# A change to a kernel

A Trainium2 kernel in raw Bass. Each change is traced through the code before it is run; then its result is given, and at the end why.

## The inputs

From the reference program:

~~~python
D_MODEL = 1024
BATCH = 1
SEQ = 256
DEPTH = 2
GRID_W = 64
CTX_LEN = 256
N_MOD = 9
D_FF = 2816
RMS_EPS = 1e-6
NEG_INF = -1e30
ROPE_THETA = 10000.0
N_MIX_GROUPS = 4
GROUP_W = D_MODEL // N_MIX_GROUPS
MIX_W = N_MIX_GROUPS * GROUP_W
MLA_HEADS = 4
MLA_NOPE = 64
MLA_ROPE = 32
MLA_V = GROUP_W // MLA_HEADS
MLA_Q_LORA = 256
MLA_KV_LORA = 128
MLA_QBLK = 128
NAT_HEADS = 4
NAT_HD = GROUP_W // NAT_HEADS
NAT_KR = 8
NAT_KC = 16
GDN_HEADS = 4
GDN_DK = 64
GDN_DV = GROUP_W // GDN_HEADS
GDN_CHUNK = 64
SSM_HEADS = 4
SSM_P = GROUP_W // SSM_HEADS
SSM_GROUPS = 2
SSM_STATE = 128
SSM_CHUNK = 128
CONV_K = 5
MLA_COLS = MLA_Q_LORA + MLA_KV_LORA + MLA_ROPE
NAT_COLS = 3 * GROUP_W
GDN_QK = GDN_HEADS * GDN_DK
GDN_QKV = 2 * GDN_QK + GDN_HEADS * GDN_DV
GDN_COLS = GDN_QKV + GROUP_W + 4 * GDN_HEADS
SSM_XBC = GROUP_W + 2 * SSM_GROUPS * SSM_STATE
SSM_COLS = GROUP_W + SSM_XBC + 2 * SSM_HEADS
IN_COLS = MLA_COLS + NAT_COLS + GDN_COLS + SSM_COLS
~~~

The reference program's inputs, by name, type and shape:

~~~text
x: float32 [1, 256, 1024]
c: float32 [1, 1024]
ctx: float32 [1, 256, 1024]
c_ctx: float32 [1024]
w_mod: float32 [2, 1024, 9216]
b_mod: float32 [2, 9216]
norm_g: float32 [2, 6, 1024]
ffn1_w1: float32 [2, 1024, 2816]
ffn1_w3: float32 [2, 1024, 2816]
ffn1_w2: float32 [2, 2816, 1024]
ffn2_w1: float32 [2, 1024, 2816]
ffn2_w3: float32 [2, 1024, 2816]
ffn2_w2: float32 [2, 2816, 1024]
w_in: float32 [2, 1024, 3256]
w_out: float32 [2, 1024, 1024]
mla_gq: float32 [2, 256]
mla_gkv: float32 [2, 128]
mla_wuq: float32 [2, 256, 384]
mla_wukv: float32 [2, 128, 512]
mla_gout: float32 [2, 256]
nat_rpb: float32 [2, 4, 15, 31]
nat_gout: float32 [2, 256]
gdn_conv_w: float32 [2, 5, 768]
gdn_a_log: float32 [2, 2, 4]
gdn_dt_bias: float32 [2, 2, 4]
gdn_gnorm: float32 [2, 64]
ssm_conv_w: float32 [2, 5, 768]
ssm_conv_b: float32 [2, 768]
ssm_a_log: float32 [2, 2, 4]
ssm_dt_bias: float32 [2, 2, 4]
ssm_d: float32 [2, 4]
ssm_gnorm: float32 [2, 256]
~~~

## The kernel

This version passes the check below. Parts that the changes do not touch are left out, as marked.

~~~python
from contextlib import ExitStack
import numpy as np
import concourse.bass as bass
from concourse import mybir
F32 = mybir.dt.float32
F32R = mybir.dt.float32r
ALU = mybir.AluOpType
ACT = mybir.ActivationFunctionType
AX = mybir.AxisListType.X
P = 128
RING = 4
SLOT = 8 * 272
# ... lines 13 to 23 left out
def constants(grid_w, window, theta, rope, lat):
# ... lines 25 to 40 left out
    first = np.clip(q - window // 2, 0, grid_w - window)
    c[:, C_NATM:C_NATM + grid_w] = np.where((k >= first) & (k < first + window), 0.0, NEG)
# ... lines 43 to 66 left out
def trunk(nc, out, consts, x, c, ctx, c_ctx, w_mod, b_mod, norm_g, ffn1_w1, ffn1_w3, ffn1_w2,
# ... lines 68 to 71 left out
    KC = D // P
    FF = ffn1_w1.shape[2]
    FB = FF // P
    LAT, CTX = x.shape[1], ctx.shape[1]
    T = LAT + CTX
    HALF = CTX
# ... lines 78 to 83 left out
    PARTS = 2
    HB = FB // PARTS
# ... lines 86 to 91 left out
    FFN_PIECES = [(f"{way}{part}", count) for part in range(PARTS) for way, count in (("up", HB), ("down", KC))]
# ... lines 93 to 130 left out
    with es:
# ... lines 132 to 148 left out
        scT = sb("scT", [P, 2 * KC + 32])
        mod_row = sb("mod_row", [P, 256])
        epsc = sb("epsc", [P, 2])
        std = sb("std", [P, 64])
        rst = sb("rst", [P, 64])
        gates = sb("gates", [P, 12, NT, 16])
        small = sb("small", [P, 64])
        mlaw = sb("mlaw", [P, 2 * 384 + 512])
        ps = [es.enter_context(nc.psum_tensor(f"bank{b}", [P, 512], F32)) for b in range(8)]
        sems = {}
        def sem(name):
            if name not in sems:
                sems[name] = es.enter_context(nc.semaphore(name))
            return sems[name]
        ident = cst[:, C_IDENT:C_IDENT + P]
        ones = cst[:, C_ONES:C_ONES + P]
        flip = cst[:, C_FLIP:C_FLIP + P]
        def tri(d):
            return cst[:, C_TRI + d * P:C_TRI + (d + 1) * P]
        def view(at, *shape, parts=slice(0, P)):
            n = int(np.prod(shape))
            v = arena[parts, at:at + n]
            if len(shape) == 1:
                return v
            names = "abcd"[:len(shape)]
            return v.rearrange(f"p ({' '.join(names)}) -> p {' '.join(names)}",
                               **{k: s for k, s in zip(names, shape)})
        def rounded(name, at, *shape):
            return nc.alloc_sbuf_tensor_at(name, [P, *shape], F32R, offset=arena_at + 4 * at)
# ... lines 178 to 183 stand in the diff
        silu_t = view(27648, 2, T)
        sq_in, u_in = view(8192, KC, T), view(0, KC, T)
        ul_spare = view(7680, T)
        root, inverse = view(28160, P), view(28288, P)
        yacc = view(28672, T)
        convT = view(0, 12, T)
        zgG = view(6144, NT, 272)
        zgS = view(7232, NT, 264)
        nqkT = view(8288, 4, T)
        natv = view(10336, NT, 256)
        cT = view(11360, 3, T)
        krT = view(12896, T)
        qksq = view(28288, 4, T)
        qk_root = view(28288, T)
        csq = view(28800, 3, T)
        croot = view(28288, 2, P)
        CIN = 4
        cin = view(13408, CIN, 2, 260)
        mqT = view(13408, NH, T)
        mkT = view(15456, NH, T)
        mlav = view(17504, NT, 256)
        natb = uT[:, 0:4, :].rearrange("p (i b) (h n) -> p i (b h) n", i=2, h=2)
        att_o = uT[:, 4:8, :]
        rope_t = uT[:, 4:6, :].rearrange("p b (h n) -> p (b h) n", h=2)
        dec = view(18528, 2, 2, NH * P)
        PROB = view(18528, T), view(19040, T), view(11360, T), view(11872, T)
# ... lines 210 to 249 left out
        wl_out, wh_out = rounded("wl_out", 16384, 1, 2048), rounded("wh_out", 18432, 1, 2048)
# ... lines 251 to 279 left out
            def link(ins):
                count[0] += 1
                ins.then_inc(s, 1)
                eng.wait_ge(s, count[0])
# ... lines 284 to 290 left out
        hh_ready, hl_ready = sem("hh_ready"), sem("hl_ready")
# ... lines 292 to 300 left out
        w1_done, silu_done, gated = sem("w1_done"), sem("silu_done"), sem("gated")
        y_mixed, y_copied, y_sq, y_summed, y_scaled = (
            sem("y_mixed"), sem("y_copied"), sem("y_sq"), sem("y_summed"), sem("y_scaled"))
# ... lines 304 to 339 left out
        Y_BANKS = (4, 7)
        Y_CREDIT, GATE_CREDIT = 2, 2
# ... lines 342 to 353 left out
        POST_BANK, PRE_BANK = 5, 4
# ... lines 355 to 383 left out
        def ysq_of(j):
            return silu_t[:, 0, :] if j == 1 else ul_spare
# ... lines 386 to 419 left out
        def _(sp):
# ... lines 421 to 436 left out
            def mod_pieces(place, first=0, last=None):
                if place not in MOD_PLAN:
                    return
                for g in range(MOD_FIRST[place] + first, MOD_FIRST[place] + (last or MOD_PLAN[place])):
                    mod_piece(g)
            def up_srcs(w1, w3, part):
                def srcs(p, n):
                    dst = ring[:, n % RING, 0:2048].rearrange("p (w k n) -> p w k n", w=2, k=KC)
                    return [(dst[:, i], w[:, :, p * P + part * HB * P:p * P + part * HB * P + P])
                            for i, w in enumerate((w1, w3))]
                return srcs
            def down_srcs(w2, part):
                def srcs(p, n):
                    dst = cols(n, HB, P)
                    return [(dst[:, a:b, :], w2[:, part * HB + a:part * HB + b, p * P:p * P + P])
                            for a, b in ((0, 6), (6, HB))]
# ... lines 453 to 514 left out
            for l in range(LAYERS):
# ... lines 516 to 542 left out
                mod_pieces(("mix", l), first=RING)
# ... lines 544 to 552 left out
        def _(pe):
# ... lines 554 to 577 left out
            def mod_product(g, bank, bank_free):
# ... lines 579 to 588 left out
                for k in range(KC):
                    at = slice(32 * (k % 4), 32 * (k % 4) + 32)
                    product = pe.matmul(bank[at, 256:512], scT[:, 2 * k:2 * k + 32], weights[:, k * 256:(k + 1) * 256],
                                        start=k < 4, stop=k >= 4)
                product.then_inc(mods_done, 1)
            def mod_work(first, last, banks=(6,)):
                def bank(g):
                    return ps[banks[(g - first) % len(banks)]]
                for g in range(first, last):
                    mod_product(g, bank(g), g if g == first else max(g - len(banks) + 1, first))
                    if g > first and len(banks) == 2:
# ... lines 600 to 610 left out
            def token_sums(bank, squares, hs, first, last):
                for i in tiles_of(hs):
                    done = pe.matmul(bank[32 * i:32 * i + 32, 0:P], ones[:, 0:32], squares[:, i * P:(i + 1) * P],
                                     start=first, stop=last)
                return done
            def start_sums():
                for m in range(KC):
                    pe.wait_ge(x_squared, m + 1)
                    done = token_sums(ps[PRE_BANK], squares_of(0)[:, m, :], (0, 1), m == 0, m == KC - 1)
                done.then_inc(sums_ready, 1)
            def prenorm(l, j, second=(None, None), third=(None, None)):
                hs = pre_halves(l, j)
                for m in range(KC):
                    pe.wait_ge(x_squared, 8 * (3 * l + j) + m + 1)
                    done = token_sums(ps[PRE_BANK], squares_of(j)[:, m, :], hs, m == 0, m == KC - 1)
                    if m == 2 and second[0] is not None:
                        mod_product(*second, second[0])
                    if m == 5 and second[0] is not None:
                        mod_turn(*second)
                done.then_inc(sums_ready, 1)
                if third[0] is not None:
                    mod_product(*third, third[0] - 1)
                spread(6 * l + 2 * j, ps[PRE_BANK], hs)
                if third[0] is not None:
                    mod_turn(*third)
            def postnorm(l, j, first):
                hs = post_halves(l, j)
                q = 3 * l + j
                if first[0] is not None:
                    mod_product(*first, first[0])
                pe.wait_ge(y_summed, (KC - 2) * (q + 1))
                token_sums(ps[POST_BANK], yacc, hs, True, False)
                pe.wait_ge(y_sq, KC * (q + 1))
                token_sums(ps[POST_BANK], ysq_of(j), hs, False, True).then_inc(sums_ready, 1)
                if first[0] is not None:
                    mod_turn(*first)
                spread(6 * l + 2 * j + 1, ps[POST_BANK], hs)
            def gap(l, j):
                first, second, third = gap_mods(l, j)
                postnorm(l, j, first)
                if after(l, j)[0] < LAYERS:
                    prenorm(*after(l, j), second, third)
            def split_product(bank, w_parts, x_parts, first, last):
                (w_hi, w_lo), (x_hi, x_lo) = w_parts, x_parts
# ... lines 655 to 660 stand in the diff
                        wait_low(pe, 0, 0, k)
                        for g in range(2):
                            ws = slice((g * KC + k) * P, (g * KC + k + 1) * P)
                            done = split_product(ps[g][:, :], (wh[:, 0, ws], wl[:, 0, ws]), (uh[:, k, :], ul[:, k, :]),
                                                 k == 0, k == KC - 1)
                            if k == KC - 1:
                                done.then_inc((w1_done, pieces_done)[g], 1)
                mod_work(4, 6, banks=(6, 7))
                blocks(0, 2)
                mod_work(6, 8, banks=(6, 7))
                blocks(2, 8)
            def ffn(l, f, hs):
                t0 = HALF * hs[0]
                i = 2 * l + f
                y0 = y_before(l, 2 * f)
                for part in range(PARTS):
                    g0 = FB * i + HB * part
                    for j, n in enumerate(PIECES[f"up{part}", l, f]):
                        b = SPLIT[n] % 2
                        pe.wait_ge(wl_ready, SPLIT[n] + 1)
                        pe.wait_ge(gated, g0 + j - 1 + GATE_CREDIT)
                        if (l, f, part, j) == (0, 0, 0, 0):
                            first_piece()
                            continue
                        fresh = part == 0 and j == 0
                        order = [(g, k) for k in range(KC) for g in range(2)] if fresh else [
                            (g, k) for g in range(2) for k in range(KC)]
                        for g, k in order:
# ... lines 689 to 696 stand in the diff
                            pe.wait_ge(params_in, 16 * PARAM_DMAS)
                            setup_params(1, ps[POST_BANK])
                        g = ffn_mod(l, f, part, j)
                        if g is not None:
                            pe.wait_ge(y_copied, y0 + KC * part + Y_CREDIT)
                            mod_product(g, ps[FFN_MOD_BANKS[j % 2]], g - 1 if j > 1 else g)
                        if j and ffn_mod(l, f, part, j - 1) is not None:
                            mod_turn(ffn_mod(l, f, part, j - 1), ps[FFN_MOD_BANKS[(j - 1) % 2]])
                    for j, n in enumerate(PIECES[f"down{part}", l, f]):
                        b = SPLIT[n] % 2
                        pe.wait_ge(wl_ready, SPLIT[n] + 1)
                        pe.wait_ge(y_copied, y0 + KC * part + j - 1 + Y_CREDIT)
                        for k in range(HB):
# ... lines 710 to 717 stand in the diff
                    kind, j, c0, w, dest = UNITS[n]
                    t0 = first_of(l, dest)
                    if gates_only(l, dest):
                        c0, w = 256, w - 256
                    bank, pw, b = ps[n % 4], IN_WIDTH[j], SPLIT[PIECES["in", l][j]] % 2
                    ws = slice(k * pw + c0, k * pw + c0 + w)
                    w_parts = wh_in[:, b, ws], wl_in[:, b, ws]
                    if kind == "fm":
                        return split_product(bank[0:w, t0:T], w_parts, (uTh[:, k, t0:T], ul_in[:, k, t0:T]),
                                             k == 0, k == KC - 1)
                    ts = slice(kind * P, (kind + 1) * P)
                    return split_product(bank[:, 0:w], (uTh[:, k, ts], ul_in[:, k, ts]), w_parts,
                                         k == 0, k == KC - 1)
                pe.wait_ge(wl_ready, SPLIT[PIECES["in", l][0]] + 1)
                for k in range(KC):
                    wait_low(pe, l, 1, k)
                    for n in range(2):
                        last = product(n, k)
                        if k == KC - 1:
                            unit_done(last, n)
                for n in range(2, NU):
                    j = UNITS[n][1]
                    if j != UNITS[n - 1][1]:
                        pe.wait_ge(wl_ready, SPLIT[PIECES["in", l][j]] + 1)
                    if n >= 4:
                        pe.wait_ge(proj_copied, NU * l + n - 3)
                    for k in range(KC):
                        last = product(n, k)
# ... lines 746 to 827 left out
            def mla_k(l, h):
                if h == 0:
                    pe.wait_ge(sem("q_rotated"), 2 * (l + 1))
                elif h == 1:
# ... lines 832 to 854 left out
            def chunks(l):
                for t in range(NT):
# ... lines 857 to 859 left out
                    elif t == 1:
# ... lines 861 to 884 left out
            def attention(l):
# ... lines 886 to 888 left out
                def scores(u):
# ... lines 890 to 900 left out
                    last = pe.matmul(bank[:, 0:n], q, k, start=True, stop=not biased, skip_group_check=True)
                    if not biased:
                        last.then_inc(sem("att_scores"), 1)
                def biases(u):
                    mx, t, h = units[u]
                    if mx == 1 and t >= 2:
                        pe.wait_ge(sem("bias_masked"), l + 1)
                        pe.matmul(ps[u % 4][:, CTX:T], flip, natb[:, t - 2, h, :], start=False, stop=True,
                                  skip_group_check=True).then_inc(sem("att_scores"), 1)
# ... lines 910 to 974 left out
            def level_mod(l, place):
                product, turn = level_mods(l, place)
                if product is not None:
                    mod_product(product, ps[5], product)
                if turn is not None:
                    mod_turn(turn, ps[5])
            def decays(bank, t, d, kind):
                last = pe.matmul(bank[:, :].rearrange("p (h n) -> p h n", h=NH), ident_r[:, :],
                                 negmask_r[:, d, :].unsqueeze(1).to_broadcast([P, NH, P]), start=True, stop=False,
                                 skip_group_check=True)
                for h in range(NH):
                    c0 = d * 8 + kind * 4 + h
                    last = pe.matmul(bank[:, h * P:(h + 1) * P],
                                     gates[:, 5, t, c0:c0 + 1].to_broadcast([P, P]), tri(d),
                                     start=False, stop=h == NH - 1, skip_group_check=True)
# ... lines 990 to 1155 left out
                                                 AT[:, d, ts[d], h * P:(h + 1) * P], vn_g[:, d, h * 64:(h + 1) * 64],
                                                 start=True, stop=True)
                        last.then_inc(sem("og_ready"), 1)
            def scan_out(l):
                mods = mix_mods(l)[3]
                mod_work(mods.start, mods.stop, banks=(0, 2))
                pe.wait_ge(mod_copied, mods.stop)
                pe.wait_ge(sem("y_taken"), outputs_before(l, NT))
                if early_out(l):
                    out_blocks(l, (0, 1), range(0, 4))
                pe.wait_ge(sem("scan_normed"), outputs_before(l, NT) // 2)
                for b, src in enumerate((o_tm, o_tm, y_tm, y_tm)):
                    for t in tiles_of(halves(l, True)):
                        last = pe.transpose(ps[b][:, t * P:(t + 1) * P],
                                            src[:, t, (b % 2) * P:(b % 2 + 1) * P], ident)
                    last.then_inc(sem("scan_feature_major"), 1)
            def out_blocks(l, ms, ks):
                t0 = first_out(l)
                for m in ms:
                    j, b = divmod(m, 2)
                    split = SPLIT[PIECES["out", l][j]]
                    if b == 0:
                        pe.wait_ge(wl_ready, split + 1)
                    pe.wait_ge(y_copied, y_before(l, 1) + m - 1 + Y_CREDIT)
                    high, low = (wh_out[:, 0], wl_out[:, 0]) if j == 0 else (wh[:, split % 2], wl[:, split % 2])
                    for k in ks:
# ... lines 1182 to 1189 stand in the diff
                if early_out(l):
                    out_blocks(l, (0, 1), range(4, KC))
                    out_blocks(l, range(2, KC), range(KC))
                else:
                    out_blocks(l, range(KC), range(KC))
            def store():
                for m in range(KC):
                    wait_x(pe, 3 * LAYERS - 1, m)
                for t in range(2):
                    for i in range(2):
                        for m in range(4):
                            last = pe.transpose(ps[2 * t + i][:, m * P:(m + 1) * P],
                                                xT[:, 4 * i + m, CTX + t * P:CTX + (t + 1) * P], ident)
                        last.then_inc(sem("out_turned"), 1)
            pe.wait_ge(head_in, 16 * HEAD_DMAS)
            pe.transpose(ps[1][:, 0:16], crow[0:16, :], ident[0:16, 0:16]).then_inc(cond_turned, 1)
            setup_x()
            pe.wait_ge(cond_ready, 1)
            mod_work(0, 2, banks=(0, 1))
            start_sums()
            pe.wait_ge(sem("mod_params_in"), 16 * MOD_PARAM_DMAS)
            setup_params(0, ps[2])
            spread(0, ps[PRE_BANK], (0, 1))
            mod_work(2, 4, banks=(6, 7))
            pe.wait_ge(mod_copied, 4)
            for l in range(LAYERS):
# ... lines 1216 to 1231 left out
        def _(act):
# ... lines 1233 to 1257 left out
            def mod_work(first, last, banks=(6,)):
                def bank(g):
                    return ps[banks[(g - first) % len(banks)]]
                for g in range(first, last):
                    if g > first and len(banks) == 2:
# ... lines 1263 to 1266 left out
            def round_piece(n, floats, high=wh):
# ... lines 1268 to 1270 left out
                A(high[:, SPLIT[n] % 2, 0:floats], ring[:, n % RING, 0:floats], ACT.Copy).then_inc(wh_ready, 1)
# ... lines 1272 to 1275 left out
            def gain(l, j, m, hs):
# ... lines 1277 to 1280 left out
                for h in hs:
                    y = uT[:, m, h * HALF:(h + 1) * HALF]
# ... lines 1283 to 1295 left out
            def prenorm(l, j, second=(None, None), third=(None, None)):
                hs = pre_halves(l, j)
                t0 = HALF * hs[0]
# ... lines 1299 to 1310 left out
            def prenorm_blocks(l, j, third=(None, None)):
                hs = pre_halves(l, j)
                t0 = HALF * hs[0]
                p = 3 * l + j
                u, high = (u_in, uTh) if j == 1 else (uT, uh)
                act.wait_ge(mod_ready, p + 1)
                for m in range(KC):
# ... lines 1318 to 1320 left out
                    for h in hs if m % 2 else hs[:-1]:
                        at = slice(h * HALF, (h + 1) * HALF)
                        last = A(u[:, m, at], u[:, m, at], ACT.Identity, scale=gpre[:, j, m, h:h + 1],
                                 bias=modT[:, l, 3 * j * KC + m, h:h + 1])
                    if m % 2 or 0 in hs:
                        link(last)
                    if m % 2 == 0:
                        act.wait_ge(u_dve, 4 * p + m // 2 + 1)
                    A(high[:, m, t0:T], u[:, m, t0:T], ACT.Copy).then_inc(uh_ready, 1)
                    if m == 1 and third[0] is not None:
                        mod_column_out(*third)
            def gap(l, j):
                first, second, third = gap_mods(l, j)
                hs = post_halves(l, j)
                if first[0] is not None:
                    mod_row_out(*first)
                norm(6 * l + 2 * j + 1, ps[POST_BANK], hs)
                for m in range(KC - 2, KC):
                    gain(l, j, m, hs)
                if first[0] is not None:
                    mod_column_out(*first)
                if after(l, j)[0] < LAYERS:
                    prenorm(*after(l, j), second, third)
            def ffn(l, f, hs):
                t0 = HALF * hs[0]
                i = 2 * l + f
                for part in range(PARTS):
                    up, down = PIECES[f"up{part}", l, f], PIECES[f"down{part}", l, f]
                    g0 = FB * i + HB * part
                    for j in range(HB):
                        if j < HB - 1:
# ... lines 1352 to 1360 stand in the diff
                            mod_column_out(ffn_mod(l, f, part, j - 1), ps[FFN_MOD_BANKS[(j - 1) % 2]])
                        if ffn_mod(l, f, part, j) is not None:
                            mod_row_out(ffn_mod(l, f, part, j), ps[FFN_MOD_BANKS[j % 2]])
                        if (l, f, part, j) == (0, 0, 0, SETUP_AFTER):
                            setup_params()
                    if part == PARTS - 1:
                        load_sqrt()
                    for j in range(KC):
                        if j < KC - 1:
                            round_piece(down[j + 1], HB * P)
                        elif part + 1 < PARTS:
                            round_piece(PIECES[f"up{part + 1}", l, f][0], 2048)
                        else:
                            round_next(l, 2 * f)
                        if part == PARTS - 1 and 1 <= j < KC - 1:
                            gain(l, 2 * f, j - 1, hs)
            def proj(l):
                def convolved(j):
                    for n, unit in enumerate(UNITS):
                        to, b = unit[4]
                        if unit[1] == j and to == "cin":
                            act.wait_ge(conv_done, 12 * l + b + 1)
                            bias = prm[:, l, 180 + b - 6:181 + b - 6] if b >= 6 else 0.0
                            c = convT[:, b, first_of(l, unit[4]):T]
                            A(c, c, ACT.Silu, bias=bias).then_inc(conv_act, 1)
                        elif unit[1] == j and to in ("zgG", "zgS") and not gates_only(l, unit[4]):
                            act.wait_ge(proj_copied, NU * l + n + 1)
                            z = {"zgG": zgG, "zgS": zgS}[to][:, b, 0:256]
                            A(z, z, ACT.Silu)
                for n, (kind, j, c0, w, (to, b)) in enumerate(UNITS):
# ... lines 1391 to 1400 left out
                    elif to == "krT":
                        dst, src = krT[64:96, :], bank[64:96, :]
                    elif to in ("cT", "nqkT"):
# ... lines 1404 to 1529 left out
            def att_squares(l):
                act.wait_ge(sem("att_out"), ATT_BEFORE[l + 1] // 2)
                t0 = HALF * halves(l, True)[0]
# ... lines 1533 to 1539 left out
            def level_mod(l, place):
                product, turn = level_mods(l, place)
                if product is not None:
                    mod_row_out(product, ps[5])
# ... lines 1544 to 1595 left out
            def scan(l):
# ... lines 1597 to 1622 left out
                for m in range(4):
                    A(uh[:, m, t0:T], uT[:, m, t0:T], ACT.Copy).then_inc(uh_ready, 1)
# ... lines 1625 to 1630 left out
                for b in range(4):
                    act.wait_ge(sem("scan_feature_major"), 4 * l + b + 1)
                    A(uh[:, 4 + b, t0:T], ps[b][:, t0:T], ACT.Copy, scale=prm[:, l, NORM_AT[b]:NORM_AT[b] + 1]
# ... lines 1634 to 1659 left out
            A(scT[:, 0:2 * KC].rearrange("p (k v) -> p v k", v=2), ps[1][:, 0:16].rearrange("p (v k) -> p v k", v=2),
              ACT.Silu).then_inc(cond_ready, 1)
# ... lines 1662 to 1684 left out
        def _(dve):
# ... lines 1686 to 1695 left out
            def setup():
                V.memset(epsc[:, 0:1], EPS)
                V.memset(epsc[:, 1:2], EPS * GDN_SCALE ** -2).then_inc(sem("const_set"), 1)
                for n in range(GATE_CREDIT):
                    V.memset(small[:, 52 + n:53 + n], 0.0).then_inc(gated, 1)
                    V.memset(small[:, 54 + n:55 + n], 0.0).then_inc(hl_ready, 1)
                for n in range(Y_CREDIT):
                    V.memset(small[:, 56 + n:57 + n], 0.0).then_inc(y_copied, 1)
            def split_rest(n, floats, parts=(wh, wl)):
# ... lines 1705 to 1708 left out
                high, low = parts
                b = SPLIT[n] % 2
                TT(low[:, b, 0:floats], at, high[:, b, 0:floats].bitcast(F32), ALU.subtract
# ... lines 1712 to 1725 left out
            def pre_gains(l, j):
                dve.wait_ge(mod_copied, MOD_PIECES * l + 12 * j + 8)
                both = modT[:, l, 3 * j * KC:(3 * j + 2) * KC, :]
                link(TT(both, both, wide(prm[:, l, 3 * j * KC:(3 * j + 2) * KC], 2), ALU.add))
                g = wide(prm[:, l, 72 + 2 * j * KC:72 + (2 * j + 1) * KC], 2)
                link(STT(gpre[:, j], part(l, 3 * j + 1), 1.0, g, ALU.add, ALU.mult))
                V.memset(small[:, 58:59], 0.0).then_inc(mod_ready, 1)
            def start_gains(i):
                dve.wait_ge(mod_copied, 2 * i + 2)
                at = slice(2 * i, 2 * i + 2)
                both = modT[:, 0, 0:2 * KC, :].rearrange("p (s m) v -> p s m v", s=2)[:, :, at, :]
                bias = prm[:, 0, 0:2 * KC].rearrange("p (s m) -> p s m", s=2)[:, :, at]
                link(TT(both, both, wide(bias, 2), ALU.add))
                link(STT(gpre[:, 0, at], modT[:, 0, KC + 2 * i:KC + 2 * i + 2, :], 1.0,
                         wide(prm[:, 0, 72 + 2 * i:74 + 2 * i], 2), ALU.add, ALU.mult))
                if i == 0:
                    V.memset(small[:, 58:59], 0.0).then_inc(mod_ready, 1)
            def post_gains(l, j):
                dve.wait_ge(mod_copied, MOD_PIECES * l + 12 * j + 12)
                gate = part(l, 3 * j + 2)
                link(TT(gate, gate, wide(prm[:, l, (3 * j + 2) * KC:(3 * j + 3) * KC], 2), ALU.add))
# ... lines 1747 to 1760 left out
            def prenorm_blocks(l, j):
                hs = pre_halves(l, j)
                t0 = HALF * hs[0]
                p, n = 3 * l + j, 6 * l + 2 * j
                u, high, low = (u_in, uTh, ul_in) if j == 1 else (uT, uh, ul)
                dve.wait_ge(inverse_spread, n + 1)
                for m in range(KC + 1):
                    if m < KC:
                        if p:
                            wait_x(dve, p - 1, m)
                        elif m % 2 == 0:
                            start_gains(m // 2)
                        TT(u[:, m, t0:T], xT[:, m, t0:T], ps[PRE_BANK][:, t0:T], ALU.mult).then_inc(x_scaled, 1)
                        if m % 2 == 0:
                            dve.wait_ge(x_scaled, 8 * p + m + 1)
                            TS(u[:, m, CTX:T], u[:, m, CTX:T], gpre[:, j, m, 1:2],
                               modT[:, l, 3 * j * KC + m, 1:2], ALU.mult, ALU.add).then_inc(u_dve, 1)
                    if m:
                        b = m - 1
                        dve.wait_ge(uh_ready, split_before(l, j) + b + 1)
                        TT(low[:, b, t0:T], u[:, b, t0:T], high[:, b, t0:T].bitcast(F32), ALU.subtract
                           ).then_inc(ul_pool if b % 2 else ul_ready, 1)
            def y_block(q, j, m, y1, y, t0):
                dve.wait_ge(y_copied, y1 + Y_CREDIT)
                if m >= 2:
                    dve.wait_ge(y_summed, (KC - 2) * q + m - 1)
                dst = yacc if m == 0 else ysq_of(j)
                TT(dst[:, t0:T], y, y, ALU.mult).then_inc(y_sq, 1)
# ... lines 1789 to 1794 stand in the diff
                norm(n, hs)
                dve.wait_ge(inverse_spread, n + 1)
                for m in range(KC + 1):
                    if m < KC:
                        y = uT[:, m, t0:T]
                        dve.wait_ge(y_gained, KC * q + m + 1)
                        TT(y, y, ps[POST_BANK][:, t0:T], ALU.mult).then_inc(y_scaled, 1)
                    if m and m - 1 not in POOL_ADDS:
                        dve.wait_ge(y_scaled, KC * q + m)
                        x = xT[:, m - 1, t0:T]
                        TT(x, x, uT[:, m - 1, t0:T], ALU.add).then_inc(x_ready, 1)
            def ffn(l, f, hs):
                t0 = HALF * hs[0]
                i, q = 2 * l + f, 3 * l + 2 * f
                y0 = y_before(l, 2 * f)
                for part in range(PARTS):
                    up, down = PIECES[f"up{part}", l, f], PIECES[f"down{part}", l, f]
                    g0 = FB * i + HB * part
                    for j in range(HB):
                        if j < HB - 1:
# ... lines 1815 to 1824 stand in the diff
                            neg_a()
                    if part == PARTS - 1:
                        post_gains(l, 2 * f)
                    for j in range(KC):
                        if j < KC - 1:
                            split_rest(down[j + 1], HB * P)
                        elif part + 1 < PARTS:
                            split_rest(PIECES[f"up{part + 1}", l, f][0], 2048)
# ... lines 1833 to 1839 stand in the diff
                        if part == PARTS - 1:
                            y_block(q, 2 * f, j, y0 + KC * part + j + 1, y, t0)
                postnorm(l, 2 * f, hs)
            def conv(l):
                dve.wait_ge(pads_zero, l + 1)
                for j in range(len(IN_PIECES)):
                    if j + 1 < len(IN_PIECES):
                        split_in(l, j + 1)
                    for b in [unit[4][1] for unit in UNITS if unit[1] == j and unit[4][0] == "cin"]:
                        dve.wait_ge(proj_copied, NU * l + CIN_UNIT[b] + 1)
                        s0 = first_of(l, ("cin", b)) // CTX
                        src = cin[:, b % CIN, s0:2, :]
                        dst = convT[:, b, :].rearrange("p (s n) -> p s n", s=2)[:, s0:2]
                        w0 = 120 + b if b < 6 else 150 + b - 6
                        link(TS(dst, src[:, :, 0:256], prm[:, l, w0:w0 + 1], None, ALU.mult))
                        for k in range(1, 5):
                            last = STT(dst, src[:, :, k:k + 256], prm[:, l, w0 + 6 * k:w0 + 6 * k + 1], dst,
                                       ALU.mult, ALU.add)
                            if k < 4:
                                link(last)
                        last.then_inc(conv_done, 1)
                    if j == 3:
                        qk_inverses(l)
                    if j == 5:
                        gate_raw(l)
                    if j == 6:
                        qk_scale(l)
# ... lines 1867 to 1887 left out
            def gate_raw(l):
                dve.wait_ge(proj_copied, NU * l + IN_LAST_UNIT[4] + 1)
                for w, raw in enumerate((zgG[:, :, 264:272], zgS[:, :, 256:264])):
                    for d in range(2):
                        bias = gpar[:, l, d * 8 + w * 4:d * 8 + w * 4 + 4].unsqueeze(1).to_broadcast([P, NT, 4])
                        last = TT(G[0][:, :, d * 8 + w * 4:d * 8 + w * 4 + 4], raw[:, :, d * 4:d * 4 + 4], bias,
                                  ALU.add)
                link(last)
                STT(G[1], G[0], -1.0, G[0], ALU.mult, ALU.max).then_inc(sem("gate_dve"), 1)
            def gate_steps(l):
                dve.wait_ge(sem("gate_act"), 2 * l + 1)
                link(TS(G[3], G[2], 1.0, None, ALU.add))
                V.memset(small[:, 59:60], 0.0).then_inc(sem("gate_dve"), 1)
                link(TS(G[5], G[3], -1.0, None, ALU.add))
# ... lines 1902 to 1904 left out
                link(STT(G[5], G[0], 0.0, G[5], ALU.max, ALU.add))
                link(TS(G[7][:, :, 0:8], G[7][:, :, 0:8], 1.0, None, ALU.add))
                link(V.reciprocal(G[7][:, :, 0:8], G[7][:, :, 0:8]))
                dve.wait_ge(sem("gate_act"), 2 * l + 2)
                link(TT(G[6], G[5], G[4], ALU.add))
# ... lines 1910 to 1951 left out
            def rope_q(l):
# ... lines 1953 to 1958 left out
                link(TT(q, q, rt, ALU.add))
            def rope_k(l):
# ... lines 1961 to 1965 left out
                link(TT(kr, kr, rt[:, 0, :], ALU.add))
                link(V.tensor_copy(mkT[lo, :, :], krT[lo, :].unsqueeze(1).to_broadcast([32, NH, T])))
            def mask_bias(l):
# ... lines 1969 to 1971 left out
                TT(nb, nb, mask, ALU.add).then_inc(sem("bias_masked"), 1)
# ... lines 1973 to 1987 left out
            def lanes_begin(l):
# ... lines 1989 to 1991 left out
                link(TT(lane_b[:, :, :], lane_a[:, :, :], lane_a[:, ::-1, ::-1], ALU.add))
# ... lines 1993 to 2009 left out
            def lanes_flip(l):
                dve.wait_ge(sem("lane_updated"), lane_count[0])
                link(TS(flat[1], flat[2], cst[:, C_DIR:C_DIR + 1], None, ALU.mult))
                link(STT(lane_b[:, :, :], lane_c[:, ::-1, ::-1], cst[:, C_DIR + 1:C_DIR + 2], lane_b[:, :, :],
                         ALU.mult, ALU.add))
# ... lines 2015 to 2017 left out
            def attention(l):
                units, u0, pairs = att_units(l), ATT_BEFORE[l], att_pairs(l)
                def top(u):
                    n = keys(units[u][1]) * P
                    dve.wait_ge(sem("att_scores"), u0 + u + 1)
                    V.tensor_reduce(small[:, u % 4:u % 4 + 1], ps[u % 4][:, 0:n], AX, ALU.max, negate=True
# ... lines 2024 to 2061 left out
            def att_norm(l):
                dve.wait_ge(sem("att_norm_spread"), l + 1)
                t0 = HALF * halves(l, True)[0]
# ... lines 2065 to 2105 left out
            def scan(l):
                V.memset(S_g[:, :, :], 0.0)
                for n in range(NT):
# ... lines 2109 to 2142 left out
                    if n < NT - 1:
# ... lines 2144 to 2156 left out
                        if n:
                            last = TT(S_s[:, :, :], S_s[:, :, :], st, ALU.add)
# ... lines 2159 to 2164 left out
                        for s_own, at in own:
                            if n:
                                last = TT(s_own, s_own, sg[at], ALU.add)
# ... lines 2168 to 2189 left out
                for b in range(4):
                    dve.wait_ge(uh_ready, split_before(l, "out") + 4 + b + 1)
                    STT(ul[:, 4 + b, t0:T], ps[b][:, t0:T], prm[:, l, NORM_AT[b]:NORM_AT[b] + 1],
                        uh[:, 4 + b, t0:T].bitcast(F32), ALU.mult, ALU.subtract).then_inc(ul_ready, 1)
# ... lines 2194 to 2198 left out
            def last_y(l, ts):
# ... lines 2200 to 2205 left out
                for d in range(2):
                    y = y_tm[:, ts[d], :]
                    last = TT(y, y, ps[6][:, d * 256:(d + 1) * 256], ALU.add)
                last.then_inc(sem("y_taken"), 1)
                dve.wait_ge(sem("y_taken"), f + 1)
                for d in range(2):
                    y = y_tm[:, ts[d], :]
                    last = TT(y, y, y_state[:, d, :], ALU.add)
# ... lines 2214 to 2220 left out
            def finish_sums(l, h):
# ... lines 2222 to 2226 left out
                V.tensor_reduce(small[:, 32 + 2 * NH * h:32 + 2 * NH * h + 2 * NH].rearrange("p (t h) -> p t h", t=2),
                                sq_o.rearrange("p t (h n) -> p t h n", h=NH), AX, ALU.add)
                V.tensor_reduce(small[:, 48 + 4 * h:52 + 4 * h].rearrange("p (t g) -> p t g", t=2),
                                sq_y.rearrange("p t (g n) -> p t g n", g=2), AX, ALU.add
# ... lines 2231 to 2247 left out
            def add_state(n, ts, egc):
                for d in range(2 if n else 0):
                    last = TT(heads(tmp_o[:, d, :]), heads(ps[1][:, d * 256:d * 256 + 256]), wide(egc[d], 64),
                              ALU.mult)
                if n:
                    link(last)
                if n % 2:
                    for d in range(2):
                        last = TT(o_tm[:, ts[d], :], o_tm[:, ts[d], :], tmp_o[:, d, :], ALU.add)
                    link(last)
            def add_out(n, ts):
                for d in range(2):
                    within, dst = ps[3][:, d * 256:d * 256 + 256], o_tm[:, ts[d], :]
                    if not n:
                        last = V.tensor_copy(dst, within)
                    else:
                        last = TT(dst, dst if n % 2 else tmp_o[:, d, :], within, ALU.add)
                last.then_inc(sem("o_added"), 1)
            def out_proj(l, hs):
                t0 = HALF * hs[0]
                q = 3 * l + 1
                post_gains(l, 1)
                for m in range(KC):
                    if m % 2 == 0 and m // 2 + 1 < OUT_PIECES:
                        split_rest(PIECES["out", l][m // 2 + 1], 2048)
                    if m % 2:
                        dve.wait_ge(pieces_done, SPLIT[PIECES["out", l][m // 2]] + 1)
# ... lines 2275 to 2281 stand in the diff
            setup_x()
            norm(0, (0, 1))
            split_rest(PIECES["up0", 0, 0][0], 2048)
            dve.wait_ge(sem("params_act"), 1)
            prenorm_blocks(0, 0)
            for l in range(LAYERS):
                if l:
                    prenorm(l, 0)
                ffn(l, 0, pre_halves(l, 0))
                prenorm(l, 1)
                conv(l)
                meet()
                chunks(l)
                attention(l)
                levels(l)
                meet()
                scan(l)
                out_proj(l, post_halves(l, 1))
                prenorm(l, 2)
                ffn(l, 1, pre_halves(l, 2))
        @block.gpsimd
        def _(pool):
            meet = meeting(pool)
            link = linked(pool, sem("pool_link"))
            G = nc.gpsimd
            def wide(a, n):
# ... lines 2308 to 2312 left out
            def split_first(n, floats, parts=(wh, wl)):
                pool.wait_ge(wh_ready, SPLIT[n] + 1)
                pool.wait_ge(wl_ready, SPLIT[n])
                high, low = parts
                b = SPLIT[n] % 2
                G.tensor_tensor(low[:, b, 0:floats], ring[:, n % RING, 0:floats],
                                high[:, b, 0:floats].bitcast(F32), ALU.subtract).then_inc(wl_ready, 1)
            def postnorm(l, j, hs):
                t0 = HALF * hs[0]
                for m in POOL_ADDS:
                    pool.wait_ge(y_scaled, KC * (3 * l + j) + m + 1)
                    x = xT[:, m, t0:T]
                    G.tensor_tensor(x, x, uT[:, m, t0:T], ALU.add).then_inc(x_added, 1)
# ... lines 2326 to 2342 left out
            def scan(l):
# ... lines 2344 to 2378 left out
                for m in range(4):
                    pool.wait_ge(uh_ready, split_before(l, "out") + m + 1)
                    G.tensor_tensor(ul[:, m, t0:T], uT[:, m, t0:T], uh[:, m, t0:T].bitcast(F32), ALU.subtract
# ... lines 2382 to 2398 left out
            def add_y(l, n):
# ... lines 2400 to 2404 left out
                for d in range(2):
                    y = y_tm[:, ts[d], :]
                    last = G.tensor_tensor(y, y, tmp_s[:, d, :], ALU.add)
                last.then_inc(sem("y_added"), 1)
                pool.wait_ge(sem("y_added"), 2 * f + 1)
                for d in range(2 if n else 0):
                    y = y_tm[:, ts[d], :]
                    last = G.tensor_tensor(y, y, y_state[:, d, :], ALU.add)
# ... lines 2413 to 2491 left out
~~~

## The check

Each version is built for the chip and then run in the instruction-level simulator with its race detector on. The run must end, and the outputs must be finite and agree with the reference within bounds. A version can fail by a data race, a semaphore race, a deadlock, NaN or inf, wrong values, a read of memory that it has not written, or a refusal by the build. The simulator fills memory that was never written with NaN and refuses most reads of bytes that still belong to an earlier tile.

## Change 1, to the kernel above

~~~diff
--- before.py
+++ after.py
@@ -178,6 +178,7 @@
         uh, ul = rounded("uh", 0, KC, T), rounded("ul", 4096, KC, T)
         wh, wl = rounded("wh", 8192, 2, 2048), rounded("wl", 12288, 2, 2048)
         hh, hl = rounded("hh", 16384, HB, T), rounded("hl", 22016, HB, T)
+        u_both, h_both = rounded("u_both", 0, 2, KC, T), rounded("h_both", 16384, 2, HB, T)
         uTh, ul_in = rounded("uTh", ARENA, KC, T), rounded("ul_in", 15488, KC, T)
         wh_in, wl_in = rounded("wh_in", 19584, 2, SLOT), rounded("wl_in", 23936, 2, SLOT)
         sq = view(16384, KC, T)
@@ -655,6 +656,15 @@
                 pe.matmul(bank, w_hi, x_hi, start=first, stop=False)
                 pe.matmul(bank, w_hi, x_lo, start=False, stop=False)
                 return pe.matmul(bank, w_lo, x_hi, start=False, stop=last)
+            def joined_product(bank, w_parts, both, first, last):
+                w_hi, w_lo = w_parts
+                sums = bank[:, :].rearrange("p (s n) -> p s n", s=2)
+                if last:
+                    pe.matmul(sums[:, 0, :], w_lo, both[:, 0, :], start=False, stop=False, skip_group_check=True)
+                done = pe.matmul(sums, w_hi, both, start=first, stop=last, skip_group_check=True)
+                if not last:
+                    done = pe.matmul(sums[:, 0, :], w_lo, both[:, 0, :], start=False, stop=False, skip_group_check=True)
+                return done
             def first_piece():
                 def blocks(first, last):
                     for k in range(first, last):
@@ -689,8 +699,12 @@
                             if fresh and g == 0:
                                 wait_low(pe, l, 2 * f, k)
                             ws = slice((g * KC + k) * P, (g * KC + k + 1) * P)
-                            last = split_product(ps[2 * (j % 2) + g][:, t0:T], (wh[:, b, ws], wl[:, b, ws]),
-                                                 (uh[:, k, t0:T], ul[:, k, t0:T]), k == 0, k == KC - 1)
+                            if hs == (1,):
+                                last = joined_product(ps[2 * (j % 2) + g], (wh[:, b, ws], wl[:, b, ws]),
+                                                      u_both[:, :, k, t0:T], k == 0, k == KC - 1)
+                            else:
+                                last = split_product(ps[2 * (j % 2) + g][:, t0:T], (wh[:, b, ws], wl[:, b, ws]),
+                                                     (uh[:, k, t0:T], ul[:, k, t0:T]), k == 0, k == KC - 1)
                             if k == KC - 1:
                                 last.then_inc((w1_done, pieces_done)[g], 1)
                         if (l, f, part, j) == (0, 0, 0, SETUP_AFTER):
@@ -710,8 +724,12 @@
                             if j == 0:
                                 pe.wait_ge(hl_ready, g0 + k + 1 + GATE_CREDIT)
                             ws = slice(k * P, (k + 1) * P)
-                            last = split_product(ps[Y_BANKS[j % 2]][:, t0:T], (wh[:, b, ws], wl[:, b, ws]),
-                                                 (hh[:, k, t0:T], hl[:, k, t0:T]), k == 0, k == HB - 1)
+                            if hs == (1,):
+                                last = joined_product(ps[Y_BANKS[j % 2]], (wh[:, b, ws], wl[:, b, ws]),
+                                                      h_both[:, :, k, t0:T], k == 0, k == HB - 1)
+                            else:
+                                last = split_product(ps[Y_BANKS[j % 2]][:, t0:T], (wh[:, b, ws], wl[:, b, ws]),
+                                                     (hh[:, k, t0:T], hl[:, k, t0:T]), k == 0, k == HB - 1)
                         last.then_inc(pieces_done, 1)
             def proj(l):
                 def product(n, k):
@@ -1182,8 +1200,12 @@
                         if m == 0:
                             out_low(pe, l, k)
                         ws = slice(k * 256 + b * P, k * 256 + (b + 1) * P)
-                        last = split_product(ps[Y_BANKS[b]][:, t0:T], (high[:, ws], low[:, ws]),
-                                             (uh[:, k, t0:T], ul[:, k, t0:T]), k == 0, k == KC - 1)
+                        if t0:
+                            last = joined_product(ps[Y_BANKS[b]], (high[:, ws], low[:, ws]), u_both[:, :, k, t0:T],
+                                                  k == 0, k == KC - 1)
+                        else:
+                            last = split_product(ps[Y_BANKS[b]][:, :], (high[:, ws], low[:, ws]),
+                                                 (uh[:, k, :], ul[:, k, :]), k == 0, k == KC - 1)
                     if KC - 1 in ks:
                         last.then_inc(pieces_done if b else y_mixed, 1)
             def out_proj(l):
@@ -1352,9 +1374,13 @@
                             round_piece(up[j + 1], 2048)
                         else:
                             round_piece(down[0], HB * P)
-                        act.wait_ge(w1_done, g0 + j + 1)
-                        act.wait_ge(hl_ready, g0 + j - 1 + GATE_CREDIT)
-                        A(silu_t[:, j % 2, t0:T], ps[2 * (j % 2)][:, t0:T], ACT.Silu).then_inc(silu_done, 1)
+                        if hs == (1,):
+                            act.wait_ge(sem("w1_summed"), HB * part + j + 1)
+                            A(silu_t[:, j % 2, t0:T], silu_t[:, j % 2, 0:t0], ACT.Silu).then_inc(silu_done, 1)
+                        else:
+                            act.wait_ge(w1_done, g0 + j + 1)
+                            act.wait_ge(hl_ready, g0 + j - 1 + GATE_CREDIT)
+                            A(silu_t[:, j % 2, t0:T], ps[2 * (j % 2)][:, t0:T], ACT.Silu).then_inc(silu_done, 1)
                         act.wait_ge(gated, g0 + j + 1 + GATE_CREDIT)
                         A(hh[:, j, t0:T], silu_t[:, j % 2, t0:T], ACT.Copy).then_inc(hh_ready, 1)
                         if j and ffn_mod(l, f, part, j - 1) is not None:
@@ -1789,6 +1815,8 @@
                 if 1 <= m < KC - 1:
                     dve.wait_ge(y_sq, KC * q + m + 1)
                     TT(yacc[:, t0:T], yacc[:, t0:T], ysq_of(j)[:, t0:T], ALU.add).then_inc(y_summed, 1)
+            def both_halves(dst, bank):
+                return V.tensor_reduce(dst, bank[:, :].rearrange("p (s n) -> p n s", s=2), AX, ALU.add)
             def postnorm(l, j, hs):
                 t0 = HALF * hs[0]
                 q, n = 3 * l + j, 6 * l + 2 * j + 1
@@ -1815,10 +1843,17 @@
                             split_rest(up[j + 1], 2048)
                         else:
                             split_rest(down[0], HB * P)
+                        ht, product = silu_t[:, j % 2, t0:T], ps[2 * (j % 2) + 1][:, t0:T]
+                        if hs == (1,):
+                            dve.wait_ge(w1_done, g0 + j + 1)
+                            total = silu_t[:, j % 2, 0:t0]
+                            both_halves(total, ps[2 * (j % 2)]).then_inc(sem("w1_summed"), 1)
+                            product = total
                         dve.wait_ge(pieces_done, SPLIT[up[j]] + 1)
                         dve.wait_ge(silu_done, g0 + j + 1)
-                        ht = silu_t[:, j % 2, t0:T]
-                        TT(ht, ht, ps[2 * (j % 2) + 1][:, t0:T], ALU.mult).then_inc(gated, 1)
+                        if hs == (1,):
+                            link(both_halves(total, ps[2 * (j % 2) + 1]))
+                        TT(ht, ht, product, ALU.mult).then_inc(gated, 1)
                         dve.wait_ge(hh_ready, g0 + j + 1)
                         TT(hl[:, j, t0:T], ht, hh[:, j, t0:T].bitcast(F32), ALU.subtract).then_inc(hl_ready, 1)
                         if (l, f, part, j) == (0, 0, 0, SETUP_AFTER):
@@ -1833,7 +1868,13 @@
                         dve.wait_ge(pieces_done, SPLIT[down[j]] + 1)
                         y = uT[:, j, t0:T]
                         bank = ps[Y_BANKS[j % 2]][:, t0:T]
-                        if part == 0:
+                        if hs == (1,):
+                            if part == 0:
+                                both_halves(y, ps[Y_BANKS[j % 2]]).then_inc(y_copied, 1)
+                            else:
+                                link(TT(y, y, ps[Y_BANKS[j % 2]][:, 0:HALF], ALU.add))
+                                TT(y, y, bank, ALU.add).then_inc(y_copied, 1)
+                        elif part == 0:
                             V.tensor_copy(y, bank).then_inc(y_copied, 1)
                         else:
                             TT(y, y, bank, ALU.add).then_inc(y_copied, 1)
@@ -2275,7 +2316,10 @@
                     else:
                         dve.wait_ge(y_mixed, KC // 2 * l + m // 2 + 1)
                     y = uT[:, m, t0:T]
-                    V.tensor_copy(y, ps[Y_BANKS[m % 2]][:, t0:T]).then_inc(y_copied, 1)
+                    if t0:
+                        both_halves(y, ps[Y_BANKS[m % 2]]).then_inc(y_copied, 1)
+                    else:
+                        V.tensor_copy(y, ps[Y_BANKS[m % 2]][:, :]).then_inc(y_copied, 1)
                     y_block(q, 1, m, y_before(l, 1) + m + 1, y, t0)
                 postnorm(l, 1, hs)
             setup()
~~~

### Trace

1. Hunks in order.
- Aliases: `u_both` [P,2,KC,T] at 0 and `h_both` [P,2,HB,T] at 16384, both F32R.
- PE: new `joined_product`, which writes a whole bank as two 256-column halves.
- PE `ffn` up: banks 0 to 3, for `hs == (1,)`.
- PE `ffn` down: `Y_BANKS` 4 and 7.
- PE `out_blocks`: banks 4 and 7, when `t0` is nonzero.
- ACT `ffn`: waits on the new `w1_summed`, reads `silu_t[:, j % 2, 0:t0]`, and drops the `w1_done` and `hl_ready` waits in that branch.
- DVE: new `both_halves` reduce; `ffn` up adds `total` and `w1_summed`.
- DVE `ffn` down: joined forms of the copy and the add into `y`.
- DVE `out_proj`: a reduce in place of the copy.

2. Aliases. KC = 8, T = 512, HB = 22/2 = 11. `uh` covers 0 to 4096 and `ul` starts at 4096, so `u_both[:,0]` is `uh` and `u_both[:,1]` is `ul`. `hh` is 11*512 = 5632 floats from 16384, ending at 22016 where `hl` starts, so `h_both` matches too. The bytes are written under the names `uh`, `ul`, `hh` and `hl`, at the same addresses and with the same F32R dtype. No new space is taken. Whether the builder ties F32R producers to names is not visible.

3. Arithmetic of `joined_product`. k = 0: `w_hi` times (x_hi, x_lo) fills both halves with start, then `w_lo*x_hi` adds into half 0. k = 3: the same two, without start. k = 7 (or 10): `w_lo*x_hi` comes first, then the full-width one with stop. Half 0 holds w_hi·x_hi + w_lo·x_hi and half 1 holds w_hi·x_lo. Their sum is exactly the three terms of `split_product`. Does start destroy anything? The Trainium skill's PSUM page says `first_mm` clears the bits of the whole bank on the written quadrants; the starting matmul overwrites all 512 columns and sets those bits, so the later adds accumulate. One group per bank is open, even in the `fresh` order, where g picks different banks. This closes.

4. Legality. The moving operand is [P,2,256] with a step of 4096 or 5632 elements inside the partition: 512 columns, the limit. The output is one 2 KiB bank. `both_halves` reads `p n s` with steps 1 and 256, reduces the innermost axis, and writes 256 fp32 values to SBUF. It has one PSUM input. The part-1 adds also have one PSUM and one SBUF input. All are legal.

5. Input readiness. Up: `wait_low(pe, l, 2 * f, k)` runs at g == 0 before block k is read. The low part is subtracted after `uh_ready`, so both halves of `u_both` at k exist. Down: `pe.wait_ge(hl_ready, g0 + k + 1 + GATE_CREDIT)` at j = 0 covers `hh` and `hl` at k. Out: `out_low(pe, l, k)` at m = 0 precedes the reads; its body is left out, but the old product read `ul` at the same point. Only columns `t0:T` are read, the ones written for this half.

6. Up loop in the last layer, l = 1, f = 1, g0 = 33 for part 0. j = 0: PE finishes bank 0 and raises `w1_done` to 34. DVE, after `split_rest(up[1])`, waits for 34, reduces bank 0 into `total`, and raises `w1_summed` to 1. ACT waits for 0 + 0 + 1 = 1, writes the upper half, and raises `silu_done`. DVE waits for `pieces_done` and `silu_done`, reduces bank 1 over `total` under `link`, multiplies, and raises `gated` to 36. ACT waits for 33 + 0 + 1 + 2 = 36. Middle, part 1, j = 5: `w1_summed` reaches 17, and ACT waits for 11 + 5 + 1 = 17. Last: 22 against 22. The count has no layer offset: is this branch entered only once? Attention in the last layer still needs the context rows, and layer 0 must keep both halves, so only (1,1) runs with latents alone; the definition of `pre_halves` is left out.

7. Could this cycle deadlock? ACT rounds `up[j + 1]` before waiting for `w1_summed`. DVE splits that piece and then needs only PE's current product. PE at j needs `gated` of j-2. No wait points forward.

8. Dropped `hl_ready` wait on ACT. ACT at j overwrites `silu_t[:, j%2, t0:T]`, last read by the DVE subtract of j-2. Does `w1_summed` cover that read? The reduce comes after that subtract on DVE, which the Trainium skill calls strict FIFO, and between them DVE waits for `hh_ready` of j-1. The skill's warning concerns a following read of fresh output. Here the subtract has a full further handshake behind it, and the DRAIN rule starts the next op only after the pipe empties. At the part boundary slot 0 serves j = 10 and then j = 0. PE's down loop waited for all eleven `hl_ready` values before the new `w1_done`, and DVE observes that before `w1_summed`. This closes.

9. Overwriting `total`. ACT's read ends before `silu_done`, which DVE awaits ahead of the second reduce. The multiply reads it after `link`. The write at j+2 follows `gated` and `hh_ready` handshakes.

10. The new lower half overlaps others. `silu_t[:,1,0:256]` is 28160 to 28416, exactly `root` and `inverse`. Does the j = 1 write catch a late read? PE reads `inverse` in `spread` before any up product, and DVE waits for `w1_done` 35 first. The next `norm` writes `root` behind `sums_ready`, which needs every `y_sq`, all after the last up multiply. `silu_t[:,0,0:256]` at 27648 to 27904 was mixer space; the `out_proj` chain and its norms stand between. `ysq_of(1)` writes only `t0:T`.

11. Banks. `w1_done` is raised by the last g = 0 product, so DVE reads bank 0 while PE may write bank 1: different banks. The fresh order ends g0, g1 at k = 7, so bank 0 is finished too. PE's `gated, g0 + j - 1 + GATE_CREDIT` means index j-2 is gated, after both reduces. ACT no longer reads these banks here.

12. Down and out. Part 0 reduces into `y` and raises `y_copied`. Part 1 adds columns 0:256 under `link`, then the upper half, raising `y_copied` once, so the counts stand. PE reuses bank 4 or 7 after `y_copied` two blocks back. `out_blocks` now fills the lower half as well. Under `early_out` the lower halves of 4 and 7 must be free after `y_taken`; the scan's readers are left out, but bank collisions already required whole-bank order. The split call with k 0–3 and then 4–7 keeps one group open in banks 4 and 7, while transposes go to banks 0 to 3. Zero `t0` keeps the old path with full slices.

13. Forecast. No fault emerges. The riskiest new access is DVE writing `silu_t[:,1,0:256]` over `root`/`inverse`, closed by `dve.wait_ge(w1_done, g0 + j + 1)` behind PE's in-order `spread`. Residual risk lies in unseen `pre_halves`, the lower halves of banks 4 and 7 under `early_out`, and builder treatment of aliases. A pass is expected.

Verdict before the run: it passes the check (chance of passing: 83 in 100).

### Result

The version read memory that it had not written, or went out of bounds.

~~~text
RuntimeError: Attempt to read data for sbuf tensor u_both_57 (id: 32) accessed memory that's potentially conflicting with
  - uh_51 (line 177, 
~~~

## Trying a fix

The message refuses a read made through `u_both_57`, because bytes it covers conflict with `uh_51`; the rest, after `line 177`, is cut. Step 2 found the addresses equal and left open whether the names matter: they do. `uh` and `ul` are separate allocations at 0 and 4096. ACT writes `uh`, DVE and Pool write `ul`, and nothing writes through `u_both`, allocated over both. The first joined read is likely in `out_blocks` of the last layer. The added line `u_both, h_both = rounded(...)` set this off. `h_both` repeats the slip over `hh` (16384) and `hl` (22016). A repair must give writers and readers one allocation. Making the four old names slices of the two joint tensors does so at the declarations, without touching any producer or product.

~~~diff
--- before.py
+++ after.py
@@ -176,8 +176,8 @@
         def rounded(name, at, *shape):
             return nc.alloc_sbuf_tensor_at(name, [P, *shape], F32R, offset=arena_at + 4 * at)
-        uh, ul = rounded("uh", 0, KC, T), rounded("ul", 4096, KC, T)
+        u_both, h_both = rounded("u_both", 0, 2, KC, T), rounded("h_both", 16384, 2, HB, T)
+        uh, ul = u_both[:, 0], u_both[:, 1]
         wh, wl = rounded("wh", 8192, 2, 2048), rounded("wl", 12288, 2, 2048)
-        hh, hl = rounded("hh", 16384, HB, T), rounded("hl", 22016, HB, T)
-        u_both, h_both = rounded("u_both", 0, 2, KC, T), rounded("h_both", 16384, 2, HB, T)
+        hh, hl = h_both[:, 0], h_both[:, 1]
         uTh, ul_in = rounded("uTh", ARENA, KC, T), rounded("ul_in", 15488, KC, T)
         wh_in, wl_in = rounded("wh_in", 19584, 2, SLOT), rounded("wl_in", 23936, 2, SLOT)
~~~

Every write to the high and low parts now goes through the tensor that the joined product reads, and the addresses, the F32R dtype and the shapes seen by the printed uses stay the same. No semaphore count or space total changes. The risks are a left-out use that needs a tensor instead of a slice, a check that takes the gap between the two strided halves as read, and a fault in the later joined code that the refusal hid. A pass is likelier than not. Chance of passing: 77 in 100.

The patched version passed the check.

The passing run confirms that one allocation for writers and readers removes the refusal, and neither the gap between the strided halves nor the use of slices in left-out lines broke it. The patch only quiets the check: it changes which allocation owns the bytes and leaves addresses, operands and waits as they were. It keeps every joined product. `h_both` was mended in the same try, so no run shows its fault alone. That the first joined read is in `out_blocks` rests partly on left-out lines; the patched version was not run on a chip.

## Why change 1 failed

The rule that decides the case is the check's own: most reads of bytes that still belong to another tile are refused, and the message shows that the simulator applies it per allocation. Before the change, each product read the high and the low part through the same names under which they had been written.

A chip should not be harmed by this fault (not run): an operand is a start address and steps, as the Trainium skill's SBUF page says, and the values there are the intended ones, written behind the same semaphores.

On a chip. Only the checker objects to this; by the code and the pages no harm to the result on a chip follows (not run).

The trace in hindsight. Step 2 went wrong: "The bytes are written under the names `uh`, `ul`, `hh` and `hl`, at the same addresses" was taken as enough. It set down the deciding fact and then left only whether F32R producers are tied to names as "not visible". Two printed things were there to use: the check's rule on bytes of an earlier tile, and the call of `nc.alloc_sbuf_tensor_at` in `rounded`, with a name for each tensor. Step 5 then proved time order for the bytes, not ownership.

Step 6 miscounts: with l = 1 and f = 1, i = 3, so `g0 = FB * i + HB * part` is 66 for part 0, not 33. `w1_done` reaches 67, and ACT waits for `gated` 69. The 35 in step 10 should be 68. The wait logic is unaffected, and the patched version passed.

Step 8 leans on the DRAIN too strongly: the Trainium skill's VectorE page says that a next op which is not held starts earlier. No run shows a fault there.

To carry over. When a change reads existing bytes through a second named allocation, check that the bytes were written under that same tensor. Matching addresses, dtype and semaphore order do not satisfy this simulator; slices of one allocation do.
